# A change to a kernel

A Trainium2 kernel in Tile. Each change is traced through the code before it is run; then its result is given, and at the end why.

## The inputs

From the reference program:

~~~python
D_MODEL = 1024
BATCH = 1
SEQ = 512
DEPTH = 2
DEC_BATCH = 8
DEC_SEQ = 4
PAST_LEN = 4096
PAGE_SIZE = 128
N_META = 16
N_AB = (DEPTH + 1) // 2
N_C = DEPTH // 2
GLA_HEADS = 4
GLA_DK = D_MODEL // 4
GLA_DV = D_MODEL // 2
GLA_HK = GLA_DK // GLA_HEADS
GLA_HV = GLA_DV // GLA_HEADS
GLA_GATE_RANK = 16
GLA_GATE_NORM = 16.0
GLA_CHUNK = 16
GLA_COLS = 2 * GLA_DK + 2 * GLA_DV + GLA_GATE_RANK
RWKV_DIM = D_MODEL // 2
RWKV_HEAD = 64
RWKV_HEADS = RWKV_DIM // RWKV_HEAD
RWKV_DECAY_RANK = 64
RWKV_A_RANK = 64
RWKV_GATE_RANK = 128
RWKV_COLS = 3 * RWKV_DIM + RWKV_DECAY_RANK + RWKV_A_RANK + RWKV_GATE_RANK
RWKV_GN_EPS = 64e-5
AB_COLS = GLA_COLS + RWKV_COLS
AB_OUT = GLA_DV + RWKV_DIM
GDN_HEADS = 8
GDN_HEAD = 128
GDN_DIM = GDN_HEADS * GDN_HEAD
GDN_CONV = 4
GDN_CHUNK = 64
C_COLS = 4 * GDN_DIM + 2 * GDN_HEADS
D_FF = 2816
FFN_CONV = 3
LN_EPS = 1e-5
NORM_EPS = 1e-6
DEEPNORM_ALPHA = (2.0 * DEPTH) ** 0.25
DEEPNORM_BETA = (8.0 * DEPTH) ** -0.25
~~~

The reference program's inputs, by name, type and shape:

~~~text
x_prompt: float32 [1, 512, 1024]
x_sample: float32 [8, 4, 1024]
state_gla: float32 [1, 8, 4, 64, 128]
state_rwkv: float32 [1, 8, 8, 64, 64]
state_rwkv_shift: float32 [1, 8, 1024]
state_gdn: float32 [1, 8, 8, 128, 128]
state_gdn_conv: float32 [1, 8, 3, 3072]
state_ffn_conv: float32 [2, 8, 2, 2816]
meta_tokens: float32 [16, 1024]
w_in_ab: float32 [1, 1024, 3344]
gla_gate_w2: float32 [1, 16, 256]
gla_gate_b: float32 [1, 256]
gla_norm_g: float32 [1, 512]
rwkv_mu: float32 [1, 1792]
rwkv_w0: float32 [1, 512]
rwkv_w2: float32 [1, 64, 512]
rwkv_a0: float32 [1, 512]
rwkv_a2: float32 [1, 64, 512]
rwkv_g2: float32 [1, 128, 512]
rwkv_k_k: float32 [1, 512]
rwkv_k_a: float32 [1, 512]
rwkv_r_k: float32 [1, 8, 64]
rwkv_ln_g: float32 [1, 512]
rwkv_ln_b: float32 [1, 512]
w_out_ab: float32 [1, 1024, 1024]
w_in_c: float32 [1, 1024, 4112]
gdn_conv_w: float32 [1, 4, 3072]
gdn_A_log: float32 [1, 8]
gdn_dt_bias: float32 [1, 8]
gdn_norm_g: float32 [1, 128]
w_out_c: float32 [1, 1024, 1024]
w_up: float32 [2, 1024, 5632]
ffn_conv_w: float32 [2, 3, 2816]
ffn_conv_b: float32 [2, 2816]
w_down: float32 [2, 2816, 1024]
ln_mix_g: float32 [2, 1024]
ln_mix_b: float32 [2, 1024]
ln_ffn_g: float32 [2, 1024]
ln_ffn_b: float32 [2, 1024]
~~~

## The kernel

This version passes the check below. Parts that the changes do not touch are left out, as marked.

~~~python
import math
from itertools import chain
from contextlib import ExitStack, contextmanager
import numpy as np
import concourse.bass as bass
import concourse.tile as tile
from concourse import mybir
CFG = {'FE': 0, 'NA': 8, 'R0': 0.35, 'R1': 0.8, 'O0': 1000, 'O1': 600, 'RO': 0, 'R2': 0.3, 'R3': 0.3, 'O2': 1500, 'O3': 1500, 'NW': 2, 'CV': 1, 'LC': 0, 'GS': 0, 'XM': 1, 'ST': 0, 'WV': 0, 'SO': 0, 'RS': 0, 'FP': 0, 'P0': 2, 'P1': 2, 'PC': 1, 'PE': 1}
cfg = lambda n, d: CFG.get(n, d)
OFF = cfg('OFF', 1000)
F32 = mybir.dt.float32
F32R = mybir.dt.float32r
F16 = mybir.dt.float16
U32 = mybir.dt.uint32
AF = mybir.ActivationFunctionType
ALU = mybir.AluOpType
PSUM = bass.MemoryType.PSUM
D = 1024
KT = 8
NP = 528
NS = 32
NT = 560
NX = 568
NFF = 22
PARTS = ((0, 8), (8, 8), (16, 6))
TILES = [(0, 112), (112, 112), (224, 112), (336, 96), (432, 128)]
ALPHA = math.sqrt(2.0)
LN_EPS = 1e-5
NORM_EPS = 1e-6
GN_EPS = 64e-5
ES = math.exp(-0.5)
VEC = {}
# ... lines 33 to 41 left out
NVEC = _n
class K:
    def __init__(self, ctx, tc, a, o):
        self.ctx, self.tc, self.nc, self.a, self.o = ctx, tc, tc.nc, a, o
        self.cp = ctx.enter_context(tc.tile_pool(name="const", bufs=1))
        self.table = False
        self.rp = ctx.enter_context(tc.tile_pool(name="rp", bufs=1))
        self.wp = ctx.enter_context(tc.tile_pool(name="wp", bufs=2))
        self.nw, self.every = 0, 1
        self.cut = KT
        self.side, self.rate, self.credit, self.pre, self.raw, self.lo = None, 0, 0, [], [], None
    def consts(self):
# ... lines 54 to 56 left out
        self.ident16 = self.cp.tile([128, 128], F16, name="ident16")
# ... lines 58 to 60 left out
        self.sel = self.cp.tile([128, 128], F32R, name="sel")
        nc.scalar.mul(self.sel, self.ones, self.pick[:, 2:3])
        s, w = VEC["lmg0"][0], 64
        self.neg = self.cp.tile([128, w], F32, name="neg")
        nc.vector.tensor_scalar_mul(self.neg, self.vec[:, s : s + w], -1.0)
        self.o1r = self.cp.tile([128, 128], F32R, name="o1r")
        nc.scalar.copy(self.o1r, self.o1024)
        self.mid = self.cp.tile([128, NT], F32, name="mid")
        self.eps = {}
        for v in (LN_EPS, NORM_EPS, 4 * NORM_EPS, 512 * NORM_EPS**2, GN_EPS, 1.0):
            t = self.cp.tile([128, 1], F32, name=f"eps{len(self.eps)}")
# ... lines 72 to 74 left out
    def later(self):
        tc = self.tc
        p = tc.cur_priority
        tc.cur_priority = p + 1000000
        yield
        tc.cur_priority = p
    def const(self, name, shape):
        t = self.cp.tile(shape, F32, name=name)
        self.nc.sync.dma_start(t, self.a[name])
        return t
    def v(self, name, i=0, n=1):
        s, w = VEC[name]
        return self.vec[:, s + i : s + i + n]
    def centre(self, bank, xh):
        for c, m in H280:
            ps = bank("pc")
            for i in range(KT):
                self.nc.tensor.matmul(ps[:, :m], self.o1r, xh[:, i, c : c + m], start=(i == 0), stop=(i == KT - 1))
            self.nc.scalar.copy(self.mid[:, c : c + m], ps[:, :m])
    def split(self, src, hi, lo, eng=None):
        self.nc.scalar.copy(hi, src)
        (eng or self.nc.vector).tensor_sub(lo, src, hi.bitcast(F32))
    def x_tiles(self, pool=None):
        return tuple((pool or self.xp).tile([128, KT, NX], F32R, tag=t, name=t) for t in ("xh", "xl"))
    def r_tile(self):
        return self.rp.tile([128, KT, NT], F32, tag="r", name="r")
    def ahead(self, src, k):
        self.pre.append(self.prepared(src, k))
    def aheads(self, *srcs):
        for src in srcs:
            self.ahead(src, KT)
            yield
    def weights(self, src, k):
        return self.pre.pop(0) if self.pre else self.prepared(src, k)
    def fetch(self, src, k):
        raw = self.wp.tile([128, KT, 128], F32, tag="wraw", name="wraw", bufs=cfg("RB", 3))
        self.nc.sync.dma_start(raw[:, :k, : src.shape[-1]], src)
        return raw
    def proj_n(self, pool, src, xh, xl, cols, evict, room=None):
        w, _ = self.prepared(src, KT, room) if room else self.weights(src, KT)
        for c, m in cols:
            ps = pool.tile([128, 512], F32, tag="pj", name="ph")
            for i in range(KT):
                for x in (xh, xl):
                    self.nc.tensor.matmul(
                        ps[:64, :m], w[:, i], x[:, i, c : c + m], start=(i == 0 and x is xh), stop=(i == KT - 1 and x is xl)
                    )
            evict(slice(c, c + m), ps[:64, :m])
            yield
    def prepared(self, src, k, room=None):
        raw = self.raw.pop(0) if self.raw else self.fetch(src, k)
        w = room or [self.wp.tile([128, KT, 128], F32R, tag=t, name=t) for t in ("wh", "wl")]
        n = src.shape[-1]
        wh, wl = (w[0][:, :, :n], w[0][:, :, n : 2 * n]) if n < 128 else (x[:, :k] for x in w)
        self.nw += 1
        for i in range(0, k, self.cut):
            s = slice(i, min(k, i + self.cut))
            self.split(raw[:, s, :n], wh[:, s], wl[:, s], self.lo if self.nw % self.every == 0 else None)
        return (w[0][:, :, : 2 * n], None) if n < 128 else (wh, wl)
    def accum(self, ps, w, k, xh, xl, c, m, part=None):
        for i in part or range(k):
            for n, (a, x) in enumerate(((w[0], xh), (w[0], xl), (w[1], xh))):
                self.nc.tensor.matmul(
                    ps[:, :m], a[:, i, :], x[:, i, c : c + m], start=(i == 0 and n == 0), stop=(i == k - 1 and n == 2)
                )
    def proj(self, ps, src, k, xh, xl, cols):
        w = self.weights(src, k)
        for j, (c, m) in enumerate(cols):
            self.accum(ps[:, j], w, k, xh, xl, c, m)
    def proj_h(self, pool, src, k, xh, xl, cols, evict):
        w = self.weights(src, k)
        for c, m in cols:
            ps = pool.tile([128, 512], F32, tag="pj", name="ph")
            self.accum(ps, w, k, xh, xl, c, m)
            evict(slice(c, c + m), ps[:, :m])
            yield
    def beside(self, gen, rate, off=OFF):
        self.side, self.rate, self.credit, self.off = gen, rate, 0.0, off
    def tick(self):
        self.credit += self.rate
        tc = self.tc
        while self.side is not None and self.credit >= 1:
            self.credit -= 1
            tc.cur_priority = tc.cur_priority + self.off
            if next(self.side, self) is self:
                self.side = None
            tc.cur_priority = tc.cur_priority - self.off
    def rest(self, off=0):
        if self.side is not None:
            self.tc.cur_priority = self.tc.cur_priority + off
            for _ in self.side:
                pass
            self.tc.cur_priority = self.tc.cur_priority - off
        self.side = None
# ... lines 169 to 197 left out
    def log_exp(self, after):
        if self.table:
            return None
        self.table = True
        i = self.nc.scalar.preload_act_table_set("natural_log_exp_and_others")
        self.behind(i, after)
        return i
    def tanh(self, out, x, **a):
        self.table = False
        return self.nc.scalar.activation(out, x, AF.Tanh, **a)
    def behind(self, ins, first):
        if first is None:
            return
        self.tc.add_manual_dep(
            ins.ins, first.ins.name, mybir.DependencyInfo(mybir.DependencyClass.NoSync, mybir.DependencyReason.SCHED_ONLY),
            reason="table set",
        )
    def small_h(self, bank, lhsT, rhs, evict, log_exp=False):
        for c, m in H280:
            ps = bank("psm")
            last = self.nc.tensor.matmul(ps[:, :m], lhsT, rhs[:, c : c + m], start=True, stop=True)
            if log_exp and c == 0:
                table = self.log_exp(last)
            i = evict(slice(c, c + m), ps[:, :m])
            if log_exp:
                self.behind(i, table)
    def small(self, ps, lhsT, rhs, cols, start=True, stop=True):
        for j, (c, m) in enumerate(cols):
            self.nc.tensor.matmul(ps[:, j, :m], lhsT, rhs[:, c : c + m], start=start, stop=stop)
def room_for_reads(k, pool, **a):
    z = pool.tile([128, 576], F32, name="zq", **a)
    k.nc.gpsimd.memset(z, 0.0)
    return z
def sample_reads(k, z, xs, load, ps):
    for n, x in enumerate(xs):
        own = z[:, 32 * n : 32 * n + 544].rearrange("p (b w) -> p b w", w=68)[:, :, 0:4]
        k.nc.gpsimd.tensor_copy(own, x.rearrange("p (b c) -> p b c", c=4))
    for b in range(8):
        if b % 4 == 0:
            s = load(b // 4)
        k.nc.tensor.matmul(ps, z[:, 64 * b : 64 * b + 64], s[:, b % 4], start=(b == 0), stop=(b == 7))
def stack(k, x, a, quarters):
    nc = k.nc
    hi, q = slice(96, 128), [slice(32 * i, 32 * i + 32) for i in range(4)]
    h, l = (1, 2) if quarters == "hlhl" else (2, 1)
    nc.scalar.copy(a[q[3]], x[hi])
    nc.vector.tensor_sub(a[q[l]], x[hi], a.bitcast(F32)[q[3]])
    nc.gpsimd.tensor_copy(a[q[h]], a.bitcast(F32)[q[3]])
    nc.scalar.copy(a[q[0]], a.bitcast(F32)[q[l]])
class Tags:
    def __init__(self, pool, own):
        self.pool, self.own = pool, own
    def tile(self, shape, dt, tag, **a):
        return self.own.get(tag, self.pool).tile(shape, dt, tag=tag, **a)
class Banks:
    def __init__(self, tc, es, name, turn):
        self.pools = [es.enter_context(tc.tile_pool(name=f"{name}{i}", bufs=1, space=PSUM)) for i in range(4)]
        self.turn, self.kept = list(turn), False
    def tile(self, *a, **b):
        n = next(n for n in self.turn if n or not self.kept)
        self.turn.remove(n)
        self.turn.append(n)
        return self.pools[n].tile(*a, **b)
def weave(*gens):
    gens = list(gens)
    while gens:
        for g in list(gens):
            if next(g, g) is g:
                gens.remove(g)
        yield
def run(*gens):
    for g in gens:
        for _ in g:
            pass
H280 = [(0, 280), (280, 280)]
HX = [(0, 284), (284, 284)]
HC = [(0, 264), (264, 296)]
def h2(ap, n=280):
    return ap.rearrange("p (h c) -> p h c", c=n)
class Span:
    def __init__(self, t0):
        self.t0, self.pr, self.nt = t0, NP - t0, NT - t0
        self.w, self.c = self.nt // 2, self.pr // 2
        self.halves = [(0, self.w), (self.w, self.w)]
        self.conv = [(0, self.c), (self.c, self.c + NS)]
ALL = Span(0)
LAST = Span(12)
def ffn(k, l, sn, xh, xl, r, pp, lead, nxt):
    nc, tc = k.nc, k.tc
    P, N, C, G = sn.pr, sn.nt, sn.c, sn.pr + 2
    E = G + 46
    with ExitStack() as es:
        sp = es.enter_context(tc.tile_pool(name=f"ffn{l}", bufs=2))
        hp = es.enter_context(tc.tile_pool(name=f"ffnh{l}", bufs=1))
        cs = hp.tile([128, NFF, 8, 2], F32, name="cs")
        nc.scalar.dma_start(cs, k.a["s_ffn"][l])
        cn = hp.tile([128, NFF, 9, 2], F32, name="cn")
        hh = hp.tile([128, KT, N], F32R, name="hh")
        hl = hp.tile([128, KT, N], F32R, name="hl")
        ln = LN(k, es, f"f{l}", sp, pp, r, sn)
        for f0, nf in PARTS:
            for j in range(nf):
                f = f0 + j
                if f == PARTS[1][0] + 4:
                    pc = pp.tile([128, 2, 512], F32, tag="pj", name="pc")
# ... lines 303 to 309 left out
                else:
                    pg, pu = (pp.tile([128, 2, 512], F32, tag="pj", name=n) for n in ("pg", "pu"))
                    k.proj(pg, k.a["w_up"][l, 2 * f], KT, xh, xl, sn.conv)
                    k.proj(pu, k.a["w_up"][l, 2 * f + 1], KT, xh, xl, sn.conv)
                gp = sp.tile([128, 578], F32, tag="gp", name="gp")
# ... lines 315 to 322 left out
                ac = sp.tile([128, 578], F32, tag="ac", name="ac")
# ... lines 324 to 328 left out
                th = sp.tile([128, 578], F32, tag="th", name="th")
                k.tanh(th[:, 0:E], ac[:, 0:E], scale=0.5)
                nc.vector.scalar_tensor_tensor(th[:, 0:E], th[:, 0:E], 1.0, ac[:, 0:E], op0=ALU.add, op1=ALU.mult)
                h = sp.tile([128, N], F32, tag="h", name="h")
# ... lines 333 to 342 left out
            if f0 + nf < NFF:
                for m in range(KT):
                    pd = pp.tile([128, 2, 512], F32, tag="pj", name="pd")
# ... lines 346 to 355 left out
def out_proj(k, l, sn, name, y, residual, pp):
    nc, tc = k.nc, k.tc
    with ExitStack() as es:
        hp = es.enter_context(tc.tile_pool(name=f"oph{l}", bufs=1))
        mh = hp.tile([128, KT, sn.nt], F32R, name="mh")
        ml = hp.tile([128, KT, sn.nt], F32R, name="ml")
# ... lines 362 to 368 left out
def mixed(k, y, mh, ml, sn):
    for c, w in sn.halves:
        s = slice(c, c + w)
        for m in range(KT):
            k.split(y[:, m, sn.t0 + c : sn.t0 + c + w], mh[:, m, s], ml[:, m, s])
class LN:
    def __init__(self, k, es, name, sp, pp, r, sn, alpha=1.0):
        self.k, self.pp, self.r, self.sn, self.alpha = k, pp, r, sn, alpha
        pool = lambda n, bufs=1: es.enter_context(k.tc.tile_pool(name=f"ln{name}{n}", bufs=bufs))
        self.wps = {m: pool(m) for m in (2, 3, 4, 5, 6, 7, 0, 1)}
        hp, self.sp = pool(""), sp or pool("q", 2)
        h = lambda n: [hp.tile([128, 2, sn.w], F32, tag=f"{n}{i}", name=n) for i in range(2)]
        self.sq, self.lead = h("lnsq"), None
        self.sum, self.c = (hp.tile([128, 2, sn.w], F32, name=n) for n in ("lnsum", "lnc"))
        u = None if sp else hp.tile([128, 2, sn.w], F32, name="lnu")
        self.u = lambda m: u[:, m % 2] if u is not None else sp.tile([128, 578], F32, tag="gp", name="lnu")[:, 0 : sn.w]
    def bank(self, name):
        return self.pp.tile([128, 2, 512], F32, tag="pj", name=name)
    def run(self, src, n, xh, xl, g, b, nxt):
        k = self.k
        room = lambda t, m, n=n: self.wps[m].tile([128, n, 128], F32R, name=t)
# ... lines 390 to 439 left out
    def square(self, s, p):
        q = self.sp.tile([128, 578], F32, tag="th", name="lnq")[:, 0 : self.sn.nt].rearrange("p (h c) -> p h c", h=2)
        return q, self.k.nc.scalar.square(q, self.r[:, 2 * p : 2 * p + 2, s])
# ... lines 443 to 473 left out
def tiles(w):
    return w.reshape(-1, 128, w.shape[1] // 128, 128).transpose(2, 1, 0, 3)
def cols(v):
    return v.reshape(-1, 128).T
def consts():
# ... lines 479 to 484 left out
    I, O = np.eye(128), np.ones((128, 128))
# ... lines 486 to 512 left out
    def put(name, x):
        s, w = VEC[name]
        vec[:, s : s + w] = x
# ... lines 516 to 564 left out
        s_gla=i["state_gla"][0].transpose(1, 2, 0, 3).reshape(2, 128, 8, 128),
# ... lines 566 to 573 left out
def pairs(b, L):
    return max(0, -(-(L - b) // (2 * b)))
def upper(ap, b, L):
    m = pairs(b, L)
    if m == 1:
        return ap[..., 0:b]
    return ap[..., 0 : 2 * b * m].rearrange("... (k c) -> ... k c" if len(ap.shape) == 2 else "p n (k c) -> p n k c", c=2 * b)[..., 0:b]
def lower(ap, b, L):
    full = L // (2 * b)
    out = []
    if full:
        out.append(ap[:, :, 0 : full * 2 * b].rearrange("p n (k c) -> p n k c", c=2 * b)[:, :, :, b : 2 * b])
    if L - full * 2 * b > b:
        out.append(ap[:, :, full * 2 * b + b : L])
    return out
def tri_inverse(k, pool, pp, tag, lv, a, Wr, L, n):
    nc = k.nc
    two = lambda name: pool.tile([128, 2, n, 128], F16, tag="so" + tag, name=name, bufs=2)
    ps = lambda name: pp.tile([128, n, 128], F32, tag="mx" + tag, name=name)
# ... lines 593 to 595 left out
    Xs = [pool.tile([128, n, 128], F16, tag="X" + tag, name="X"), wx[:, 1]]
# ... lines 597 to 603 left out
    for q in range(1, 7):
# ... lines 605 to 609 left out
        X = Xs[q % 2]
# ... lines 611 to 643 left out
def tri_solve(k, pool, pp, tag, sub, W, ah, al, idr, R, L):
    nc = k.nc
    _, kd, n, w = R.shape
    m = min(n, 512 // (kd * w))
    tl = lambda name: pool.tile([128, kd, m, w], F32R, tag="so" + tag, name=name, bufs=2)
    def prod(name, terms):
        t = pp.tile([128, m, kd, w], F32, tag="mx" + tag, name=name)
        for i in range(m):
            e = min(m, i + max(1, 256 // (kd * w)))
            for j, (a, x) in enumerate(terms):
                y = x[:L, :, i:e].rearrange("p k n v -> p n k v")
                nc.tensor.matmul(t[:L, i:e], a(h0 + i), y, start=(j == 0), stop=(j == len(terms) - 1))
        return t[:L].rearrange("p n k v -> p k n v")
# ... lines 657 to 665 left out
        p1 = prod("p1", [(lambda i: idr[:L, :L], x0), (h(ah), x0), (h(al), x0)])
# ... lines 667 to 675 left out
class RWKV:
    def __init__(self, k, keep, core, pj, mx, y):
        self.k, self.kp, self.pc, self.pj, self.mx, self.y = k, keep, core, pj, mx, y
        self.prs, self.bk = {}, {}
        self.idr = keep.tile([128, 128], F32R, name="idr")
        k.nc.scalar.mul(self.idr, k.ident, -1.0)
    def load(self, pool, name, shape):
        t = pool.tile(shape, F32, name=name)
        self.k.nc.sync.dma_start(t, self.k.a[name])
        return t
    def consts(self):
        self.g2 = self.load(self.kp, "g2", [128, 512])
        self.msk = self.load(self.kp, "m_bk", [128, 2, 2, 128])
        self.lv = self.load(self.kp, "lv", [128, 7, 128])
    def lora(self, g0, sp, xh, xl):
# ... lines 691 to 693 left out
        h = lambda n, w: sp.tile([128, w], F32, name=n)
# ... lines 695 to 701 left out
        self.wa = sp.tile([128, NT], F32, name="wa")
        yield from self.zrow(12, self.wa)
        k.tanh(self.wa[0:64], self.wa[0:64])
        self.gl = self.kp.tile([128, NT], F32, name="gl")
# ... lines 706 to 709 left out
    def zrow(self, i, z):
        k, nc = self.k, self.k.nc
        zb = self.sp.tile([128, 1 + NX], F32, tag="zb", name="zb", bufs=cfg('ZB', 1))
        zm = self.sp.tile([128, NX], F32, tag="zm", name="zm", bufs=cfg('ZM', 1))
        nc.gpsimd.memset(zb[:, 0:1], 0.0)
        def evict(s, ps):
            nc.scalar.copy(zb[:, 1 + s.start : 1 + s.stop], ps)
            nc.scalar.activation(zm[:, s], ps, AF.Copy, scale=self.omu[:, i : i + 1])
# ... lines 718 to 720 left out
        st(z, zb[:, 0:NT], mu, zm[:, 0:NT], op0=ALU.mult, op1=ALU.add)
        first = lambda t: t[:, NP:NT].rearrange("p (b c) -> p b c", c=4)[:, :, 0:1]
        st(first(z), zb[:, 1 + NT : 1 + NX].unsqueeze(2), mu, first(zm), op0=ALU.mult, op1=ALU.add)
    def pair(self, p):
        k, nc, y = self.k, self.k.nc, self.y
        st, act = nc.vector.scalar_tensor_tensor, nc.scalar.activation
        small = lambda w, x, f, *t: k.small_h(lambda n: self.stb(n, (128, 512)), w, x, f, *t)
        P = lambda name, w=NT: self.kp.tile([128, w], F32, tag=f"{name}{p}", name=name)
        T = lambda name: self.sp.tile([128, NT], F32, tag=name, name=name)
        cs = slice(128 * p, 128 * p + 128)
        pool = self.g0 if p < 2 else self.kp
        ra = pool.tile([128, 2, NT], F32, tag=f"ra{p}", name="ra")
        r0, a0 = ra[:, 0], ra[:, 1]
        if p % 2 == 0:
            bn2 = pool.tile([128, 2, NT], F32, tag=f"bn{p}", name="bn")
            self.bk[p // 2] = (bn2, y[:, 6:8] if p < 2 else self.kp.tile([128, 2, NT], F32, tag="kt", name="kt"))
        bn, kt = (x[:, p % 2] for x in self.bk[p // 2])
        v = y[:, 4 + p] if p < 2 else P("vf")
        bo = y[:, p]
        kr, c = T("kr"), T("cum")
# ... lines 741 to 753 left out
        pe = self.pc.tile([128, 13], F32, tag=f"pe{p}", name="pe", bufs=1)
        for i, (t0, L) in enumerate(TILES[:4]):
            nc.gpsimd.tensor_copy(pe[:, i : i + 1], r0[:, t0 + L - 1 : t0 + L])
        nc.gpsimd.tensor_copy(pe[:, 4:5], r0[:, NP - 1 : NP])
        nc.gpsimd.tensor_copy(pe[:, 5:13].unsqueeze(2), r0[:, NP:NT].rearrange("p (b c) -> p b c", c=4)[:, :, 3:4])
# ... lines 759 to 769 left out
        yield
        self.prs[p] = dict(p=p, ra=ra, bn=bn, kt=kt, vf=v, pe=pe)
    def spare(self, i, shape, name, dt=F32):
        return self.pc.tile(shape, dt, tag=("sp0", "sp1")[i], name=name, bufs=1)
    def stb(self, name, shape=(128, 2, 128)):
        return self.mx.tile(list(shape), F32, tag="st", name=name, bufs=cfg('SB', 2))
    def prep(self, prs, i):
        k, nc = self.k, self.k.nc
        mm = nc.tensor.matmul
        t0, L = TILES[i]
        ty = int(i == 4)
        tl = slice(t0, t0 + L)
        c0 = 0 if i else 1
        par = str(i % 2)
        P = lambda tag, shape, dt=F32: self.pc.tile(shape, dt, tag=tag + par, name=tag, bufs=1)
        bank = lambda shape, name: self.mx.tile(shape, F32, tag=f"mx{par}", name=name)
        tk = P("tk", [128, 2, 3, 128])
        R = P("R", [128, 2, 4, 64])
        for j, d in enumerate(prs):
            pt = bank([128, 4, 128], "pt")
            for n, x in enumerate((d["bn"], d["kt"], d["vf"], d["ra"][:, 1])):
                if n < 3 or i:
                    nc.tensor.transpose(pt[:L, n], x[:, tl], k.ident)
            nc.scalar.copy(tk[:L, j], pt[:L, 0:3])
            if i:
# ... lines 795 to 797 left out
        for j, d in enumerate(prs):
            pms = [bank([128, 2, 2, 128], "pm") for h in range(2)]
            for n, x in enumerate((d["bn"], d["kt"])):
                for h in range(2):
                    hs = slice(64 * h, 64 * h + 64)
                    mm(pms[h][:L, n, :, :L], x[hs, tl], d["ra"][hs, :, tl], start=True, stop=True)
            for n, x in ((1, ma), (0, mr)):
                for h in range(2):
# ... lines 806 to 815 left out
        W = tri_inverse(k, self.pc, self.mx, par, self.lv, ma[:, 0], P("Wr", [128, 4, 128], F32R), L, 4)
# ... lines 817 to 830 left out
        G = None
        if i:
            pg = bank([128, 2, 128], "pg")
            G = P("al", [128, 2, 128])
# ... lines 835 to 838 left out
    def read_states(self, prs):
        k, nc = self.k, self.k.nc
        ps, zq = self.stb("psr"), room_for_reads(k, self.pc, tag="ma1", bufs=1)
        for j, d in enumerate(prs):
            def load(n):
                sb = self.pc.tile([128, 4, 128], F32, tag=("sp0", "sp1", "ah1", "Wr1")[2 * j + n], name="sb", bufs=1)
                nc.sync.dma_start(sb, k.a["s_rwkv"][d["p"]][:, 4 * n : 4 * n + 4])
                return sb
            sample_reads(k, zq, [d["ra"][:, n, NP:NT] for n in range(2)], load, ps[64:128, j])
        sr = self.kp.tile([128, 2, 128], F32, name="sr")
        nc.scalar.copy(sr[64:128], ps[64:128])
        return sr
    def step(self, prs, i, q, S):
        k, nc = self.k, self.k.nc
        mm = nc.tensor.matmul
        t0, L = TILES[i]
        ty = int(i == 4)
        LP = 96 if ty else L
        tk, m, u0, G = q["tk"], q["mr"], q["u0"], q["G"]
        U = u0
        if i:
            U = self.pc.tile([128, 4, 64], F32, tag="U", name="U", bufs=1)
# ... lines 861 to 867 left out
        py = self.stb("py")
        for j, d in enumerate(prs):
            if i:
                mm(py[:, j, :LP], S[:, j], d["ra"][:, 0, t0 : t0 + LP], start=True, stop=False)
            if ty:
                mm(py[:, j, LP:L], q["sr"][64:96, j], k.ident[64:96, 64:96], start=False, stop=False)
            for h in range(2):
                hs = slice(64 * h, 64 * h + 64)
                mm(py[hs, j, :L], tk[:L, j, 2, hs], m[:L, 1, 2 * j + h, :L], start=(i == 0), stop=False)
                mm(py[hs, j, :L], U[:L, 2 * j + h], m[:L, 0, 2 * j + h, :L], start=False, stop=True)
        nc.scalar.copy(self.bk[prs[0]["p"] // 2][1][:, :, t0 : t0 + L], py[:, :, :L])
        k.tick()
        pS = self.stb("pS")
# ... lines 881 to 884 left out
        SP = self.pc.tile([128, 2, 128], F32, tag="SP", name="SP", bufs=1)
# ... lines 886 to 896 left out
    def sample_states(self, prs, tk, U, S):
        k, nc = self.k, self.k.nc
        P = lambda tag, shape, dt=F32: self.pc.tile(shape, dt, tag=tag + "1", name=tag, bufs=1)
        so2 = P("ma", [128, 2, 8, 64])
        for j, d in enumerate(prs):
            for h in range(2):
                hs = slice(64 * h, 64 * h + 64)
                nc.sync.dma_start(so2[hs, j], k.a["s_rwkv"][d["p"]][hs, :, hs])
        ks, us = [P(t, [128, 2, 3, 64], F32R) for t in ("ah", "al")], P("Wr", [128, 2, 4, 64], F32R)
        stack(k, U, us[:, 0], "hhll")
# ... lines 907 to 910 left out
        for j, d in enumerate(prs):
# ... lines 912 to 927 left out
            nc.vector.tensor_mul(so, so, d["pe"][:, 5:13].unsqueeze(2).to_broadcast([128, 8, 64]))
            nc.sync.dma_start(k.o["rwkv_s"][p], so)
            for h in range(2):
                hs = slice(64 * h, 64 * h + 64)
                nc.sync.dma_start(k.o["rwkv_p"][p][hs], S[hs, j, hs])
    def finish(self, g, c0, c1):
        k, nc = self.k, self.k.nc
# ... lines 935 to 962 left out
    def core(self, g):
        nc = self.k.nc
        prs = [self.prs[2 * g], self.prs[2 * g + 1]]
        S = self.pc.tile([128, 2, 128], F32, tag="S", name="S", bufs=1)
# ... lines 967 to 985 left out
class GLA:
    NAMES = ["q0", "q1", "k0", "k1", "v0", "v1", "v2", "v3", "g0", "g1", "g2", "g3"]
    def __init__(self, k, dram):
        self.k = k
        self.z = {n: dram.tile([128, NT], F32, name=f"z_{n}") for n in self.NAMES}
    def project(self, pj, stage, xh, xl, names):
        k, nc = self.k, self.k.nc
        for i, n in enumerate(names):
            s = stage.tile([128, NT], F32, tag=("zb", "zm")[i % 2], name="st", bufs=cfg(('ZB', 'ZM')[i % 2], 1))
            def evict(c, ps):
                if n[0] == "g":
                    k.tanh(s[:, c], ps, scale=0.5)
                    nc.vector.scalar_tensor_tensor(s[:, c], s[:, c], 1.0, ps, op0=ALU.add, op1=ALU.mult)
                else:
                    nc.scalar.copy(s[:, c], ps)
            yield from k.proj_h(pj, k.a["w_ab"][14 + self.NAMES.index(n)], KT, xh, xl, H280, evict)
            nc.gpsimd.dma_start(self.z[n], s)
    def decay(self, pj, stage, keep, xh, xl):
        k, nc = self.k, self.k.nc
        self.keep = keep
        gw2 = stage.tile([128, 512], F32, tag="w2a2", name="gw2")[0:64, 0:256]
        nc.scalar.dma_start(gw2, k.a["gw2"])
        lo = stage.tile([128, NT], F32, tag="kr", name="lo")
        yield from k.proj_n(pj, k.a["w_lo"][0], xh, xl, H280, lambda c, ps: nc.scalar.copy(lo[:64, c], ps))
        self.b, self.e1, self.e2 = b, e1, e2 = [keep.tile([128, 2, NT], F32, tag=t, name=t) for t in ("ra0", "bn0", "ra1")]
        for p in range(2):
            bias = k.v("gate_b", p)
            for c, m in H280:
                pg = pj.tile([128, 512], F32, tag="pj", name="pgate")
# ... lines 1015 to 1035 left out
        self.eb = eb = keep.tile([128, 2, 13], F32, name="eb")
        for i, (t0, L) in enumerate(TILES):
            end = NP if i == 4 else t0 + L
            nc.gpsimd.tensor_copy(eb[:, :, i : i + 1], b[:, :, end - 1 : end])
        seqs = lambda t: t[:, :, NP:].rearrange("p j (b c) -> p j b c", c=4)
# ... lines 1041 to 1049 left out
    def core(self, es, mx, side, oT):
# ... lines 1051 to 1053 left out
        p1 = es.enter_context(tc.tile_pool(name="gl1", bufs=1, side=side))
        p2 = es.enter_context(tc.tile_pool(name="gl2", bufs=2, side=side))
        bank = lambda shape, name: mx.tile(shape, F32, tag="gl", name=name)
        mlm = p1.tile([128, 2, 128], F32, name="mlm")
        nc.scalar.dma_start(mlm, k.a["m_lm"])
        kbs = [[p1.tile([128, 4, 128], F32, tag=f"kb{p}{s}", name="kb") for s in range(2)] for p in range(2)]
        ats = [p1.tile([128, 4, 128], F32, name=f"at{s}") for s in range(2)]
# ... lines 1061 to 1063 left out
        prs = []
        os, qm = p1.tile([128, 4, 32], F32, name="os"), p1.tile([128, 2, 32], F32, name="qm")
        for p in range(2):
            q, kk, qt = (p1.tile([128, NT], F32, name=f"{n}{p}") for n in ("q", "k", "qt"))
            nc.sync.dma_start(q, self.z[f"q{p}"])
            nc.sync.dma_start(kk, self.z[f"k{p}"])
            b, e1, e2 = self.b[:, p], self.e1[:, p], self.e2[:, p]
            st(qt, q, 0.125, e1, op0=ALU.mult, op1=ALU.mult)
            nc.vector.tensor_mul(e2, kk, e2)
            nc.scalar.activation(e1, b, AF.Exp)
            st(q, q, 0.125, e1, op0=ALU.mult, op1=ALU.mult)
            S = p1.tile([128, 128], F32, name=f"S{p}")
            nc.gpsimd.memset(S, 0.0)
            sb = p1.tile([128, 8, 128], F32, name=f"sb{p}")
            nc.scalar.dma_start(sb, k.a["s_gla"][p])
            prs.append(dict(qt=qt, qs=q, k=kk, kh=e2, b=b, eb=self.eb[:, p], S=S, sb=sb))
        yield
        def read(p):
            d = prs[p]
            nc.gpsimd.memset(qm, 0.0)
            for h in range(2):
                hs = slice(64 * h, 64 * h + 64)
                nc.gpsimd.tensor_copy(qm[hs, h], d["qs"][hs, NP:])
            pr = bank([128, 8, 2, 4], "pr")
            for n in range(8):
                mm(pr[:, n], d["sb"][:, n], qm[:, :, 4 * n : 4 * n + 4], start=True, stop=True)
            nc.scalar.copy(os[:, 2 * p : 2 * p + 2].rearrange("p h (b c) -> p b h c", c=4), pr)
            nc.gpsimd.tensor_tensor(d["sb"], d["sb"], d["eb"][:, 5:13].unsqueeze(2).to_broadcast([128, 8, 128]), op=ALU.mult)
        for i, (t0, L) in enumerate(TILES):
            ty = int(i == 4)
            LP = 96 if ty else L
            tl = slice(t0, t0 + L)
            vf = p2.tile([128, 4, 128], F32, tag="vf", name="vf")
            for h in range(4):
                nc.sync.dma_start(vf[:, h, :L], self.z[f"v{h}"][:, tl])
            pv = bank([128, 4, 128], "pv")
            for h in range(4):
                nc.tensor.transpose(pv[:L, h], vf[:, h, :L], k.ident)
            vt = p2.tile([128, 4, 128], F32, tag="vt", name="vt")
            nc.scalar.copy(vt[:L], pv[:L])
            pk = bank([128, 2, 128], "pk")
            for p, d in enumerate(prs):
                nc.tensor.transpose(pk[:L, p], d["kh"][:, tl], k.ident)
            kh = p2.tile([128, 2, 128], F32, tag="kh", name="kh", bufs=1)
            nc.scalar.copy(kh[:L], pk[:L])
            yield
            kb = [kbs[p][ty] for p in range(2)]
            bl = blocks(L)
            for p, d in enumerate(prs):
                for n, (a, w) in enumerate(bl):
                    samp = ty and n == 3
                    s = slice(96 if samp else 0, a + w)
                    src = slice(t0 + s.start, t0 + s.stop)
                    if samp:
                        nc.scalar.activation(kb[p][:, n, s], d["b"][:, src], AF.Exp, scale=-1.0)
                    else:
                        ref = d["b"][:, t0 + a + 15 : t0 + a + 16]
                        nc.scalar.activation(kb[p][:, n, s], d["b"][:, src], AF.Exp, scale=-1.0, bias=ref)
                    nc.vector.tensor_mul(kb[p][:, n, s], kb[p][:, n, s], d["k"][:, src])
            yield
            pa = [bank([128, 2, 128], f"pa{h}") for h in range(2)]
            for p, d in enumerate(prs):
                for n, (a, w) in enumerate(bl):
                    for h in range(2):
                        hs = slice(64 * h, 64 * h + 64)
                        mm(pa[h][a : a + w, p, :L], d["qt"][hs, t0 + a : t0 + a + w], kb[p][hs, n, :L], start=True, stop=True)
            at = ats[ty]
            for h in range(2):
# ... lines 1132 to 1139 left out
            aT = p2.tile([128, 4, 128], F32, tag="aT", name="aT")
# ... lines 1141 to 1143 left out
            for p, d in enumerate(prs):
                for h in range(2):
                    hs = slice(64 * h, 64 * h + 64)
                    mm(po[h][:, p, :L], vt[:L, 2 * p + h], aT[:L, 2 * h + p, :L], start=True, stop=(i == 0))
                    if i:
                        mm(po[h][:, p, :LP], d["S"][hs], d["qs"][hs, t0 : t0 + LP], start=False, stop=True)
            for h in range(2):
                nc.scalar.copy(oT[:, h::2, tl], po[h][:, :, :L])
            if ty:
                nc.vector.tensor_add(oT[:, :, NP:], oT[:, :, NP:], os)
            yield
            for p, d in enumerate(prs):
# ... lines 1156 to 1159 left out
                if ty:
                    nc.sync.dma_start(k.o["gla_p"][p], d["S"])
            if i < 2:
                read(i)
            if i == 2:
                yield from self.finish(p1, prs, bank, oT, 0)
        if cfg("GL", 1):
            yield from self.finish(p1, prs, bank, oT, 280)
        yield from self.sample_states(p1, p2, prs, bank, kh, vt)
        if not cfg("GL", 1):
            yield from self.finish(p1, prs, bank, oT, 280)
    def sample_states(self, p1, p2, prs, bank, kh, vt):
        k, nc = self.k, self.k.nc
        ks = p1.tile([128, 512], F32R, tag="kb00", name="ks")[:, 0:384].rearrange("p (j g c) -> p j g c", j=2, g=3)
        nc.gpsimd.memset(ks.bitcast(F32)[:, :, 1], 0.0)
        vs = p2.tile([128, 4, 128], F32R, tag="aT", name="vs")
        stack(k, kh.rearrange("p j (h c) -> p j h c", h=2), ks[:, :, 0::2], "hlhl")
        stack(k, vt, vs, "hhll")
        for p, d in enumerate(prs):
            for n in range(2):
                bs = slice(4 * n, 4 * n + 4)
                ps = bank([128, 4, 128], "ps")
                for h in range(2):
                    vm = p2.tile([128, 4, 128], F32R, tag="vf", name="vm")
# ... lines 1184 to 1187 left out
                    nc.tensor.matmul(ps, ks[:, p, h : h + 2].rearrange("p g c -> p (g c)"), vm, start=(h == 0), stop=(h == 1))
                nc.vector.tensor_add(d["sb"][:, bs], d["sb"][:, bs], ps)
            yield
            nc.sync.dma_start(k.o["gla_s"][p], d["sb"])
    def finish(self, p1, prs, bank, o, c):
        k, nc = self.k, self.k.nc
        st = nc.vector.scalar_tensor_tensor
        s = slice(c, c + 280)
        qs = [d[t][:, s] for d in prs for t in ("k", "b")]
        zs = [d[t][:, s] for d in prs for t in ("qt", "qs")]
        for h in range(4):
            nc.sync.dma_start(zs[h], self.z[f"g{h}"][:, s])
            nc.scalar.square(qs[h], o[:, h, s])
        yield
        def scale(h, t, pb):
            st(o[:, h, s], o[:, h, s], k.v("gla_g", h), pb, op0=ALU.mult, op1=ALU.mult)
        room = prs[0]["kh"][:, s], self.keep.tile([128, NT], F32R, tag="bn0", name="rh"), prs[1]["kh"][:, s]
# ... lines 1205 to 1209 left out
CW = 584
class GDN:
    def __init__(self, k, es, pj, mx, xh, xl, dram, ov):
        self.k, self.pj, self.mx, self.xh, self.xl, self.dram = k, pj, mx, xh, xl, dram
        nc, tc = k.nc, k.tc
        self.pk = es.enter_context(tc.tile_pool(name="gdk", bufs=1))
        self.p1 = es.enter_context(tc.tile_pool(name="gd1", bufs=1))
        self.p2 = es.enter_context(tc.tile_pool(name="gd2", bufs=3))
        self.zg = [dram.tile([128, NT], F32, name=f"zg{h}") for h in range(4)]
# ... lines 1219 to 1224 left out
        self.cn = self.p1.tile([128, 24, 9, 3], F32, name="cn")
        self.idr = self.p1.tile([128, 128], F32R, name="idr")
        nc.scalar.copy(self.idr, k.ident)
        self.eo = self.p1.tile([128, 32], F32, name="eo")
        nc.vector.memset(self.eo, 128.0 * NORM_EPS)
    def load(self, name, shape):
        t = self.p1.tile(shape, F32, name=name)
        self.k.nc.scalar.dma_start(t, self.k.a[name])
        return t
    def tb(self, shape, name):
        return self.mx.tile(shape, F32, tag="st", name=name)
    def t1(self, tag, name):
        return self.p2.tile([128, 587], F32, tag=tag, name=name)
    def tokens(self):
        k, nc = self.k, self.k.nc
        cum = self.p1.tile([128, 2, 2, 128], F32, tag="E0", name="cum")
        room = self.p1.tile([128, 4, 128], F32, tag="kt0", name="room").rearrange("p a b -> p (a b)")
        used = [0]
        def T(*shape):
            n = math.prod(shape)
            used[0] += n
            return room[:, used[0] - n : used[0]].rearrange("p (a b) -> p a b", b=shape[-1])
# ... lines 1247 to 1249 left out
        wlo = self.p1.tile([128, 4, 128], F32R, tag="Wr0", name="wlo").rearrange("p a b -> p (a b)").rearrange("p (a b) -> p a b", b=64)
# ... lines 1251 to 1254 left out
        alike = ((slice(0, 3), 112), (slice(3, 4), 96), (slice(4, 5), 128))
        for i, (t0, L) in enumerate(TILES):
            nc.tensor.matmul(pt[:L, i], ba[:64, t0 : t0 + L], k.pick[:64, 3:19], start=True, stop=True)
        for i, L in alike:
            nc.vector.tensor_copy(tk[:L, i], pt[:L, i])
# ... lines 1260 to 1281 left out
        self.eg = self.p1.tile([128, 5, 8], F32, name="eg")
        for i, (t0, L) in enumerate(TILES):
            ty = int(i == 4)
            LP = 96 if ty else L
# ... lines 1286 to 1288 left out
        for i, L in alike:
# ... lines 1290 to 1295 left out
        self.egs = self.p1.tile([128, 8, 8], F32, name="egs")
        nc.scalar.activation(self.egs, pe, AF.Exp)
        K = lambda n: self.p1.tile([128, 5, 8], F32, name=n)
# ... lines 1299 to 1305 left out
        row = self.p1.tile([128, 8, 128], F32, tag="R0", name="row")[0:8, 0:5]
        nc.gpsimd.memset(row, 0.0)
        for i, (t0, L) in enumerate(TILES):
            pr = self.tb([8, 128], "pr")
            nc.tensor.transpose(pr[:, :L], gt[:L, i], k.ident[:L, :L])
            nc.scalar.copy(row[:, i, :L], pr[:, :L])
        self.rows = self.dram.tile([8, 5, 128], F32, name="rows")
        nc.sync.dma_start(self.rows, row)
    def conv(self, c, out, z=None):
        k, nc = self.k, self.k.nc
# ... lines 1316 to 1319 left out
        def evict(s, ps):
            nc.scalar.copy(cp[:, 3 + s.start : 267 + s.start], ps[:, 0:264])
            if s.start:
                nc.scalar.copy(sq[:, :, 3:7], ps[:, 264:296].rearrange("p (b c) -> p b c", c=4))
# ... lines 1324 to 1347 left out
    def gates(self, g):
        k, nc = self.k, self.k.nc
        if g:
            self.z = self.pk.tile([128, 4, 2, NT], F32, tag="kq0", name="zs")[:, :, 0]
        for h in range(4 * g, 4 * g + 4):
            z = self.z[:, h - 4] if g else self.t1("cp", "sg")
            def evict(s, ps):
                k.tanh(z[:, s], ps, scale=0.5)
                nc.vector.scalar_tensor_tensor(z[:, s], z[:, s], 1.0, ps, op0=ALU.add, op1=ALU.mult)
            yield from k.proj_h(self.pj, k.a["w_c"][24 + h], KT, self.xh, self.xl, H280, evict)
            if g == 0:
                nc.gpsimd.dma_start(self.zg[h], z[:, 0:NT])
    def inputs(self, g):
        k, nc = self.k, self.k.nc
        self.kq[g] = kq = self.pk.tile([128, 4, 2, NT], F32, tag=f"kq{g}", name="kq")
        def key(j):
            yield from self.conv(8 + 4 * g + j, kq[:, j, 0], None if g else self.ov[1][:, j])
            nc.scalar.square(self.ov[g][:, j], kq[:, j, 0])
# ... lines 1366 to 1369 left out
        def scale(j, s, pb):
            nc.vector.tensor_mul(kq[:, j, 0, s], kq[:, j, 0, s], pb)
# ... lines 1372 to 1383 left out
    def norm(self, pieces, terms, eps, use, tag):
        room = self.t1("ac", "rs"), self.p2.tile([128, 587], F32R, tag="ac", name="rh"), self.t1("cp", "rl")
        pool = self.pj if tag == "pj" else self.mx
        return self.k.norm(lambda n: pool.tile([128, 512], F32, tag=tag, name=n), room, pieces, terms, eps, use)
    def prep(self, g, kq, i):
        k, nc = self.k, self.k.nc
        mm = nc.tensor.matmul
        t0, L = TILES[i]
        ty = int(i == 4)
        tl = slice(t0, t0 + L)
        c0 = 0 if i else 1
        par = str(i % 2)
        P = lambda tag, shape, dt=F32: self.p1.tile(shape, dt, tag=tag + par, name=tag)
        bank = lambda shape, name: self.mx.tile(shape, F32, tag=f"mx{par}", name=name)
# ... lines 1398 to 1401 left out
        for j in range(4):
            nc.tensor.transpose(pk[:L, j], kq[:, j, 0, tl], k.ident)
        nc.vector.tensor_mul(kt[:L], pk[:L], bc(self.w))
        if i:
            nc.vector.tensor_mul(R[:L, 0], pk[:L], bc(self.egm))
        pv = bank([128, 4, 128], "pv")
        for j in range(4):
            nc.tensor.transpose(pv[:L, j], self.ov[g][:, j, tl], k.ident)
        nc.scalar.mul(R[:L, 1], pv[:L], 0.5)
        k.tick()
        Gr = P("Gr", [128, 4, 128])
        nc.sync.dma_start(Gr, self.rows[hs, i].unsqueeze(0).to_broadcast([128, 4, 128]))
        E, A = P("E", [128, 4, 128]), P("A", [128, 4, 128])
        for j in range(4):
# ... lines 1416 to 1424 left out
        for m in range(2):
            pm = bank([128, 2, 2, 128], "pm")
            for j in range(2):
                mm(pm[:L, j, :, :L], kq[:, 2 * m + j, 0, tl], kq[:, 2 * m + j, :, tl], start=True, stop=True)
            for n, x in enumerate((A, E)):
                x = x[:L, 2 * m : 2 * m + 2, :L]
# ... lines 1431 to 1435 left out
        if i:
            nc.scalar.activation(Gr[:, :, :L], Gr[:, :, :L], AF.Exp)
            if ty:
                ks = self.p1.tile([128, 4, 32], F32, tag="ks", name="ks")
                nc.vector.scalar_tensor_tensor(ks, kq[:, :, 0, NP:NT], -1.0, Gr[:, :, 96:128], op0=ALU.mult, op1=ALU.mult)
            nc.gpsimd.tensor_mul(Gr[:, :, :L], Gr[:, :, :L], kq[:, :, 1, tl])
        k.tick()
        sr = None
        if ty and cfg("GS", 1):
            sr = self.read_states(g, ks, Gr, R, bank)
        W = tri_inverse(k, self.p1, self.mx, par, self.lv, A, P("Wr", [128, 4, 128], F32R), L, 4)
# ... lines 1447 to 1450 left out
        G = None
        if i:
            pg = bank([128, 4, 128], "pg")
            G = P("al", [128, 4, 128])
            for j in range(4):
                nc.tensor.transpose(pg[:, j, :L], R[:L, 0, j], k.ident[:L, :L])
            nc.scalar.copy(G[:, :, :L], pg[:, :, :L])
        return dict(kt=kt, mr=E, u0=R[:, 1], G=G, qt=Gr, sr=sr)
    def spare(self, i, name, turn=0, dt=F32):
        tag = (("sp0", "sp1"), ("E1", "A1"), ("Gr1", "kt1"))[turn % 3][i]
        return self.p1.tile([128, 4, 128], dt, tag=tag, name=name)
    def read_states(self, g, ks, qt, R, bank):
        k, nc = self.k, self.k.nc
        ps, zq = bank([128, 4, 128], "psr"), room_for_reads(k, self.p1, tag="A1")
        for j in range(4):
            def load(n):
                tag = "sp%d" % ((2 * j + n) % cfg("SPN", 2))
                sb = self.p1.tile([128, 4, 128], F32, tag=tag, name="sb")
                nc.sync.dma_start(sb, k.a["s_gdn"][4 * g + j][:, 4 * n : 4 * n + 4])
                return sb
            sample_reads(k, zq, (qt[:, j, 96:128], ks[:, j]), load, ps[64:128, j])
        sr = self.p1.tile([128, 4, 128], F32, name="sr")
# ... lines 1473 to 1475 left out
    def step(self, g, kq, i, q, S):
        k, nc = self.k, self.k.nc
        mm = nc.tensor.matmul
        t0, L = TILES[i]
        ty = int(i == 4)
        LP = 96 if ty else L
        tl = slice(t0, t0 + L)
        kt, m, u0, G, qt = q["kt"], q["mr"], q["u0"], q["G"], q["qt"]
        U = u0
        if i:
            U = self.p1.tile([128, 4, 128], F32, tag="U", name="U")
# ... lines 1487 to 1497 left out
        py = self.tb([128, 4, 128], "py")
# ... lines 1499 to 1513 left out
        if ty:
            ks, us = (self.p1.tile([128, 4, 128], F32R, tag=t, name=n) for t, n in (("ah0", "kst"), ("al0", "ust")))
# ... lines 1516 to 1549 left out
        def scale(j, s, pb):
            st(o[:, j, s], o[:, j, s], k.v("gdn_g"), pb, op0=ALU.mult, op1=ALU.mult)
# ... lines 1552 to 1562 left out
    def core(self, g, early=0):
        nc, kq = self.k.nc, self.kq[g]
        S = self.p1.tile([128, 4, 128], F32, tag="S", name="S")
# ... lines 1566 to 1576 left out
RATES = cfg("R0", .35), cfg("R1", .6), cfg("R2", .25), cfg("R3", .25)
OFFS = cfg("O0", OFF), cfg("O1", OFF), cfg("O2", OFF), cfg("O3", OFF)
NA = cfg("NA", 8)
DRAM = bass.MemoryType.DRAM
def ab_layer(k):
    nc, tc = k.nc, k.tc
    y = k.r_tile()
    dram = k.ctx.enter_context(tc.tile_pool(name="dram0", bufs=1, space=DRAM))
    gla = GLA(k, dram)
    with ExitStack() as es:
        mx = Tags(None, {t: es.enter_context(tc.tile_pool(name=f"{t}a", bufs=2, space=PSUM)) for t in ("mx0", "mx1", "st")})
        keep = es.enter_context(tc.tile_pool(name="rwk", bufs=1))
        core = es.enter_context(tc.tile_pool(name="rwc", bufs=1))
        late = es.enter_context(tc.tile_pool(name="rwl", bufs=1))
        late = {t: late for t in ("ma1", "ah1", "al1", "Wr1", "sp0", "sp1", "tk0", "U", "S", "pe0", "pe1", "pe2", "pe3")}
        core = Tags(core, late)
        g0 = es.enter_context(tc.tile_pool(name="rwg0", bufs=1, side="right"))
        with ExitStack() as e1:
            pj = e1.enter_context(tc.tile_pool(name="pj0", bufs=4 - cfg('SB', 2), space=PSUM))
            xp = e1.enter_context(tc.tile_pool(name="xin", bufs=1, side="right"))
            xh, xl = k.x_tiles(xp)
            with tc.tile_pool(name="x0", bufs=6, side="right") as p:
                sh = keep.tile([128, KT, 9], F32, name="sh")
                for m in range(KT):
                    t = p.tile([128, NX], F32, tag="x0", name="x0")
# ... lines 1602 to 1612 left out
            k.scan = keep.tile([128, NT], F32, name="scan")
            nc.sync.dma_start(k.scan, k.a["scan"])
            stage = e1.enter_context(tc.tile_pool(name="stage0", bufs=1, side="right"))
            rw = RWKV(k, keep, core, pj, mx, y)
            run(rw.lora(g0, stage, xh, xl), rw.pair(0), rw.pair(1))
            k.centre(lambda n: pj.tile([128, 512], F32, tag="pj", name=n), xh)
# ... lines 1619 to 1625 left out
        with ExitStack() as e2:
            gp = e2.enter_context(tc.tile_pool(name="glp", bufs=4 - cfg('SB', 2), space=PSUM))
# ... lines 1628 to 1632 left out
    k.xp = k.ctx.enter_context(tc.tile_pool(name="xp", bufs=1, side="right"))
    def from_input(r, m, sn):
        nc.sync.dma_start(r, k.a["x"][:, m, 0:NT])
        nc.gpsimd.tensor_sub(r, r, k.mid)
# ... lines 1637 to 1645 left out
def c_layer(k, xh, xl, y):
    nc, tc = k.nc, k.tc
    dram = k.ctx.enter_context(tc.tile_pool(name="dram1", bufs=1, space=DRAM))
    with ExitStack() as es:
        pj = es.enter_context(tc.tile_pool(name="pj1", bufs=2, space=PSUM))
        mx = Tags(None, {t: es.enter_context(tc.tile_pool(name=f"{t}c", bufs=2, space=PSUM)) for t in ("st", "mx0", "mx1")})
        gd = GDN(k, es, pj, mx, xh, xl, dram, y)
        k.centre(lambda n: pj.tile([128, 512], F32, tag="pj", name=n), xh)
# ... lines 1654 to 1675 left out
    def residual(r, m, sn):
        nc.gpsimd.tensor_add(r, xh.bitcast(F32)[:, m, sn.t0 : NT], xl.bitcast(F32)[:, m, sn.t0 : NT])
        nc.vector.tensor_sub(r, r, k.mid[:, sn.t0 :])
# ... lines 1679 to 1682 left out
def trunk(tc, a, o):
    with ExitStack() as ctx:
        k = K(ctx, tc, a, o)
        x = ab_layer(k)
        c_layer(k, *x)
OUTS = dict(
# ... lines 1689 to 1707 left out
def kernel(**inputs):
    import concourse.bacc as bacc
    from concourse.bass_utils import run_bass_kernel_spmd
    nc = bacc.Bacc("TRN2", target_bir_lowering=False, num_devices=1)
    arrays = pack(inputs)
    a = {n: nc.dram_tensor("in_" + n, x.shape, F32, kind="ExternalInput").ap() for n, x in arrays.items()}
    o = {n: nc.dram_tensor("out_" + n, s, F32, kind="ExternalOutput").ap() for n, s in OUTS.items()}
    with tile.TileContext(nc) as tc:
        trunk(tc, a, o)
    r = run_bass_kernel_spmd(nc, [{"in_" + n: x for n, x in arrays.items()}], core_ids=[0])
    return unpack({n: r.results[0]["out_" + n] for n in OUTS})
~~~

## The check

Each version is built for the chip and then run in the instruction-level simulator with its race detector on. The run must end, and the outputs must be finite and agree with the reference within bounds. A version can fail by a data race, a semaphore race, a deadlock, NaN or inf, wrong values, a read of memory that it has not written, or a refusal by the build. The simulator fills memory that was never written with NaN and refuses most reads of bytes that still belong to an earlier tile. Tile gives a tile its slot at its first write; tiles of one tag take their slots in the order in which the code first writes them, while other ready work may be reordered; a deadlock over slots is found when the kernel is built.

## Change 1, to the kernel above

~~~diff
--- before.py
+++ after.py
@@ -1063,10 +1063,22 @@
         blocks = lambda L: [(32 * i, min(32, L - 32 * i)) for i in range((L + 31) // 32)]
         prs = []
         os, qm = p1.tile([128, 4, 32], F32, name="os"), p1.tile([128, 2, 32], F32, name="qm")
+        def values(i):
+            t0, L = TILES[i]
+            vf = p2.tile([128, 4, 128], F32, tag="vf", name="vf")
+            for h in range(4):
+                nc.sync.dma_start(vf[:, h, :L], self.z[f"v{h}"][:, t0 : t0 + L])
+            return vf
+        def states():
+            for p, d in enumerate(prs):
+                nc.scalar.dma_start(d["sb"], k.a["s_gla"][p])
+        first = values(0)
+        qkt = [[p1.tile([128, NT], F32, name=f"{n}{p}") for n in ("q", "k", "qt")] for p in range(2)]
+        for n in (1, 0):
+            for p in range(2):
+                nc.sync.dma_start(qkt[p][n], self.z[f"{'qk'[n]}{p}"])
         for p in range(2):
-            q, kk, qt = (p1.tile([128, NT], F32, name=f"{n}{p}") for n in ("q", "k", "qt"))
-            nc.sync.dma_start(q, self.z[f"q{p}"])
-            nc.sync.dma_start(kk, self.z[f"k{p}"])
+            q, kk, qt = qkt[p]
             b, e1, e2 = self.b[:, p], self.e1[:, p], self.e2[:, p]
             st(qt, q, 0.125, e1, op0=ALU.mult, op1=ALU.mult)
             nc.vector.tensor_mul(e2, kk, e2)
@@ -1075,9 +1087,9 @@
             S = p1.tile([128, 128], F32, name=f"S{p}")
             nc.gpsimd.memset(S, 0.0)
             sb = p1.tile([128, 8, 128], F32, name=f"sb{p}")
-            nc.scalar.dma_start(sb, k.a["s_gla"][p])
             prs.append(dict(qt=qt, qs=q, k=kk, kh=e2, b=b, eb=self.eb[:, p], S=S, sb=sb))
-        yield
+        for _ in range(4):
+            yield
         def read(p):
             d = prs[p]
             nc.gpsimd.memset(qm, 0.0)
@@ -1093,9 +1105,9 @@
             ty = int(i == 4)
             LP = 96 if ty else L
             tl = slice(t0, t0 + L)
-            vf = p2.tile([128, 4, 128], F32, tag="vf", name="vf")
-            for h in range(4):
-                nc.sync.dma_start(vf[:, h, :L], self.z[f"v{h}"][:, tl])
+            vf = values(i) if i else first
+            if i == 1:
+                states()
             pv = bank([128, 4, 128], "pv")
             for h in range(4):
                 nc.tensor.transpose(pv[:L, h], vf[:, h, :L], k.ident)
~~~

### Trace

1. Hunks in order.
   - Hunk 1a adds the helper `values(i)`: a `p2` tile with tag `vf` and four sync-queue loads from the DRAM tiles `z_v0..3`.
   - Hunk 1b adds the helper `states()`: scalar-queue loads of `s_gla[p]` into `d["sb"]`.
   - Hunk 1c calls `first = values(0)` at once, allocates `qkt` (six `[128, NT]` tiles in `p1`) and loads k0, k1, q0, q1 in that order.
   - Hunk 1d replaces the per-pair q/kk/qt creation by unpacking `qkt[p]`.
   - Hunk 2 drops the load `nc.scalar.dma_start(sb, k.a["s_gla"][p])` from the pair loop and turns one `yield` into four.
   - Hunk 3 takes `vf` from `values(i) if i else first` and calls `states()` at `i == 1`.

2. `qkt` order and names. The inner list is ordered `("q", "k", "qt")`. For n = 1 the load goes to `qkt[p][1]` from `z["k{p}"]`, since `'qk'[1]` is `k`. For n = 0 it goes to `qkt[p][0]` from `z["q{p}"]`. The unpack `q, kk, qt = qkt[p]` matches. Tile names q0, k0, qt0, q1, k1, qt1 give six distinct default tags, the same six as before, so `p1` does not grow. `qt` is first written by `st(qt, q, 0.125, e1, ...)`. Every read of q and kk follows its load, and Tile supplies the waits. This place closes.

3. Shape and index of `values(i)`. For i = 0, `TILES[0]` is (0, 112), giving `vf[:, h, :112]` from columns 0:112. For i = 2 it is 224:336, and for i = 4 it is 432:560, inside NT = 560. The old `tl` was the same slice. The transposes read `vf[:, h, :L]`, exactly the bytes written. The operands suit a DMA: DRAM source, SBUF destination, both fp32.

4. Slots of tag `vf`. `p2` has `bufs=2`. `first` takes one slot and `values(1)` the other. `values(2)` needs the first slot back, whose last reader is the i = 0 transposes, already emitted. The order of first writes is still 0, 1, 2, 3, 4, then `vm`. There is no cycle here: moving the first write earlier puts no other `vf` write between it and its readers.

5. Does `values(0)` read `z_v*` before projection writes it? The load formerly came after one yield and is now emitted at the generator's first step. The writer is `nc.gpsimd.dma_start(self.z[n], s)` in `project`. Its call order relative to `core` sits in the omitted lines of `ab_layer` (1619 to 1632), so the order cannot be settled from the printed code. It is not used for the verdict.

6. Four yields. A yield only hands control to the driver of the generator, and it changes interleaving rather than operands. The call that hands `core` to its driver is in omitted lines. Nothing printed counts the yields of `core`.

7. Who writes `sb` now, and when? The pair loop still allocates `sb = p1.tile([128, 8, 128], F32, name=f"sb{p}")` and puts it in `prs`, without a write. The only load is in `states()`, reached through `if i == 1: states()`. By then `prs` has both entries, so the closure itself works. Destination `[128, 8, 128]` agrees with the source, which the omitted-edge packing line reshapes to `(2, 128, 8, 128)`.

8. Who reads `sb`? `read(p)` does, twice: `mm(pr[:, n], d["sb"][:, n], qm[:, :, 4 * n : 4 * n + 4], start=True, stop=True)` for n = 0..7, then `nc.gpsimd.tensor_tensor(d["sb"], d["sb"], ...)` in place. The question is whether `states()` precedes every call of `read`.

9. The trips by hand.
   - i = 0: `vf = first`; `if i == 1` is false, so no state load. Scores and outputs are emitted, then at the end `if i < 2: read(i)` calls `read(0)`. `d = prs[0]`, and the first matmul takes `sb0[:, 0]` as its stationary operand. No instruction emitted so far writes `sb0`.
   - i = 1: `values(1)`, then `states()` loads `sb0` and `sb1`. At the end `read(1)` reads `sb1`, loaded beforehand.
   - i = 2: no read; `finish` for the first half.
   - i = 4: no state access until `sample_states`.

   So `read(1)` is served and `read(0)` is one trip too early.

10. Could another line or the scheduler save `read(0)`? Omitted lines 1156 to 1159 stand in the `for p, d in enumerate(prs)` loop before `if ty:`, where the printed neighbour stores `d["S"]`, the running state. The diff removes the one printed load of `sb` at its creation, and adds its replacement only at i = 1. Tile orders a read against writes already traced, so a later write in code order becomes a write-after-read: the scalar-queue load must wait for the eight matmuls and the gpsimd multiply. Reordering therefore cannot put the load first. Unseen lines are not assumed to write `sb`.

11. What follows downstream. The multiply would be the first write of `sb0`, with `sb0` itself as input. The load at i = 1 would then overwrite it with the undecayed state, and `nc.vector.tensor_add(d["sb"][:, bs], d["sb"][:, bs], ps)` would build `gla_s[0]` without the factor `eb`. The result of `read(0)` also goes into `os[:, 0:2]` and reaches `oT[:, :, NP:]` at i = 4. Those value errors are secondary, as the matmul's read of `sb0` comes earlier.

12. Remaining place: `qm` and the bank used by `read` keep their order and shapes. `qm` is zeroed and filled before each set of matmuls, and `pr` is a `gl` tile of 8·2·4 = 64 fp32 per partition. Nothing new arises here.

13. Weighing. The forecast rests on `read(0)` at the end of trip 0, while the only load of `sb0` is emitted in trip 1. It is met on every schedule, before the lost decay or any NaN in an output can matter. The expected first failure is a read of the tile `sb0` that nothing has written. The early load of `z_v*` is only a possible fault, of the same kind.

Verdict before the run: it reads memory that it has not written, or goes out of bounds (chance of passing: 3 in 100).

### Result

The version read memory that it had not written, or went out of bounds.

~~~text
RuntimeError: Attempt to read data for sbuf tensor sb0_3615 (id: 323) accessed memory that's potentially conflicting with
  - xl_107 (line 98, 
~~~

## Trying a fix

Steps 9 and 10 found this: the message's `sb0_3615` is the tile `sb0` of `prs[0]`, read unwritten by `read(0)`. The other name, `xl_107` (line 98), is the earlier tile whose bytes it still holds; the message is cut after it.

~~~diff
--- before.py
+++ after.py
@@ -1107,5 +1107,5 @@
             tl = slice(t0, t0 + L)
             vf = values(i) if i else first
-            if i == 1:
+            if i == 0:
                 states()
             pv = bank([128, 4, 128], "pv")
~~~

Both state tiles are now loaded in trip 0, before `read(0)`, and after the q, k and first value loads as the change wants. Tile makes the matmuls and the multiply wait. No tile or byte is added. What remains is the early `values(0)`: `p1` reusing bytes of `xl` suggests that projection ended earlier, so its DRAM sources are likely written. The four yields rest on a call in `ab_layer` that is not printed. Chance of passing: 90 in 100.

The patched version passed the check.

The run confirms that calling `states()` in trip 0 cures the fault; it was in the simulator, and the patched version was not run on a chip. The patch gives up the delay to trip 1. `sb1` needs no load before trip 1, since its first reader is `read(1)`, so that load could stay there. That projection ended before `values(0)` was the forecast's guess at left-out lines of `ab_layer`; no run tested that hunk or the four yields alone.

## Why change 1 failed

The deciding rule, that most reads of bytes still belonging to an earlier tile are refused, a matmul's read of `sb0` among them, comes from the checker. Before change 1 the load in the pair loop stood ahead of every `read` in program order, and Tile made the readers wait for it.

A chip would be harmed too (not run). By the code, `read(0)` would multiply leftover bytes into `os[:, 0:2]`, and the load in trip 1 would leave `gla_s[0]` without the factor from `eb`.

The trace in hindsight. Step 9 decided it, on the readers that step 8 had listed; both hold. Step 10 left lines 1156 to 1159 open, and the message confirms that nothing there filled the tile in time. Steps 5 and 6 rested on the left-out lines of `ab_layer`. The patched version keeps `first = values(0)` and the four yields, so its pass settles the doubt about `z_v*` in the simulator, though not for the chip. It does not have the lost decay of step 11, since both loads now precede both multiplies.

To carry over. When a load is moved from a setup loop into a trip of the main loop, list each reader by trip, in-place updates included, and check that each tile's load comes before its first reader.
